# A change to a kernel

A Trainium2 kernel in raw Bass. Each change is traced through the code before it is run; then its result is given, and at the end why.

## The inputs

From the reference program:

~~~python
D_MODEL = 1024
BATCH = 1
SEQ = 256
DEPTH = 2
D_FF = 2816
RET_HEADS = 4
RET_QK_DIM = 128
RET_V_DIM = 128
RET_CHUNK = 128
MLA_HEADS = 8
MLA_NOPE = 64
MLA_ROPE = 32
MLA_V = 64
Q_LORA = 256
KV_LORA = 128
Q_BLOCK = 128
ROPE_THETA = 10000.0
EPS = 1e-6
RET_Q_W = RET_HEADS * RET_QK_DIM
RET_V_W = RET_HEADS * RET_V_DIM
IN_SPLITS = [RET_Q_W, RET_Q_W, RET_V_W, RET_V_W, Q_LORA, KV_LORA, MLA_ROPE]
IN_WIDTH = sum(IN_SPLITS)
IN_OFFSETS = list(np.cumsum(IN_SPLITS)[:-1])
MIX_WIDTH = RET_HEADS * RET_V_DIM + MLA_HEADS * MLA_V
DEPTH_2 = 1
GRID_W = 64
ATTN_HEADS = 8
ATTN_KV_HEADS = 2
GQA_GROUP = ATTN_HEADS // ATTN_KV_HEADS
HEAD_DIM = 64
ROPE_AXIS_DIM = HEAD_DIM // 2
HGRN_HEADS = 4
HGRN_DK = 128
HGRN_DV = 128
HGRN_CHUNK = 32
HGRN_SCALE = HGRN_DK ** -0.5
N_GROUPS = 4
EXPERTS_PER_GROUP = 8
N_EXPERTS = N_GROUPS * EXPERTS_PER_GROUP
TOP_K = 2
D_EXPERT = 512
ATTN_Q_W = ATTN_HEADS * HEAD_DIM
ATTN_KV_W = ATTN_KV_HEADS * HEAD_DIM
HGRN_K_W = HGRN_HEADS * HGRN_DK
def setup_inputs(seed=0):
    out = dict(first_inputs(seed))
    for name, value in second_inputs(seed + 1).items():
        if name != "x":
            out[name + "_2"] = value
    return out
def setup_inputs(seed=0):
    import zlib
    import numpy as np
    out = dict(_drawn_inputs(seed))
    spreads = {}
    factors = {'ret_head_norm': 3.318,
     'q_lat_norm': 7.483,
     'kv_lat_norm': 6.282,
     'qn_nope': 5.081,
     'qn_rope': 8.0,
     'kn_nope': 8.0,
     'kn_rope': 8.0,
     'g_mix_2': 3.902,
     'q_norm_2': 8.0,
     'k_norm_2': 8.0,
     'hgrn_norm_2': 18.97,
     'lb_fwd_2': 3.49,
     'lb_bwd_2': 3.903,
     'b_router_group_2': 30.456,
     'b_router_expert_2': 64.0,
     'g_ffn_2': 8.0,
     'w_router_group_2': 3.465,
     'w_router_expert_2': 3.402,
     'w_exp_gate_2': 3.228,
     'w_exp_up_2': 3.019,
     'w_exp_down_2': 3.013}
    for name, (base, spread) in spreads.items():
        noise = np.random.default_rng([zlib.crc32(name.encode()), seed]).standard_normal(out[name].shape)
        drawn = base * np.exp(spread * noise) if base else spread * noise
        out[name] = __import__('jax').numpy.asarray(drawn.astype(out[name].dtype))
    for name, factor in factors.items():
        out[name] = (out[name] * factor).astype(out[name].dtype)
    return out
~~~

## The kernel

This version passes the check below. Parts that the changes do not touch are left out, as marked.

~~~python
import math
from contextlib import ExitStack
import numpy as np
import concourse.bass as bass
from concourse import mybir
ACT = mybir.ActivationFunctionType
ALU = mybir.AluOpType
F32 = mybir.dt.float32
F32R = mybir.dt.float32r
I32 = mybir.dt.int32
AX = mybir.AxisListType.X
P = 128
D = 1024
S = 256
T = S // P
KC = D // P
# ... lines 17 to 32 left out
GH, GD, GC = 4, 128, 32
# ... lines 34 to 37 left out
NG, EG, NE, FE = 4, 8, 32, 512
BS = 32
Q = P // BS
MAXB = 2 * S // BS + NE
FK = FE // P
LOGITS = NG + NE
RING = 3
NORMS = ("ffn1_norm", "mix_norm", "ffn2_norm", "ffn1_norm", "mix_norm", "ffn2_norm", "g_mix_2", "g_ffn_2")
def constants():
# ... lines 47 to 62 left out
    p, k = np.arange(P)[:, None], np.arange(MAXB + 1)[None, :]
    slots = p % BS + BS * k
    ids = np.arange(NE)[None, :]
    parts = [ids - 64, BS * k, slots, BS * np.arange(1, S // BS)[None, :], ids]
    route = np.concatenate([np.broadcast_to(w, (P, w.shape[1])) for w in parts], axis=1).astype(np.float32)
    before = np.triu(np.ones((P, P)), 1)
# ... lines 69 to 74 left out
def program(nc, a, out, stages):
    with ExitStack() as ctx:
# ... lines 77 to 87 left out
        x = at("x", [P, T, D], 96)
        xn = at("xn", [P, T, D], 104)
        hboth = at("hboth", [P, KC, 2, S], 112, F32R)
        hhi, hlo = hboth[:, :, 0, :], hboth[:, :, 1, :]
        gain = at("gain", [P, D], 128)
# ... lines 93 to 185 left out
        expert_dn = [at(f"expert_dn{e}", [P, FK, D], kb + 32) for e, kb in enumerate((0, 48, 142))]
        hcol = at("hcol", [P, KC, S], 112)
        sink = at("sink", [P, D], 132)
        logits = at("logits", [P, T, LOGITS], 120)
        pick = at("pick", [P, T, 2, NE], 121)
        both = at("both", [P, T, NE], 122)
        place = at("place", [P, T, 2, NE], 122.25)
        e8 = at("e8", [P, T, NE], 122.75)
        g4 = at("g4", [P, T, 6, NG], 123)
        x8 = at("x8", [P, T, 6, EG], 123.25)
        blocks = at("blocks", [P, 3, NE], 123.75)
        fcum = at("fcum", [P, NE + 1], 125)
        cum = at("cum", [P, NE + 1], 124.25, I32)
        one = at("one", [P, T, 12], 124.5)
        diag = at("diag", [P, 8, P], 126)
        y_sb = at("y_sb", [P, D // Q], 136)
# ... lines 202 to 205 left out
        e_hidT = at("e_hidT", [P, FK, BS], 190.5)
# ... lines 207 to 211 left out
        route = at("route", [P, 2 * NE + 2 * (MAXB + 1) + S // BS - 1], 192.5)
# ... lines 213 to 216 left out
        rel = at("rel", [P, 2 * T, MAXB + 1], 202.25)
# ... lines 218 to 231 left out
        consts_loaded = sem("consts_loaded")
# ... lines 233 to 256 left out
        x_ready = sem("x_ready")
        squares_ready = sem("squares_ready")
        xn_ready = sem("xn_ready")
# ... lines 260 to 340 left out
        stored = sem("stored")
# ... lines 342 to 352 left out
        gu_landed = [sem(f"gu_landed{e}") for e in range(RING)]
        gu_rest_landed = [sem(f"gu_rest_landed{e}") for e in range(RING)]
        gu_half_done = sem("gu_half_done")
        down_landed = [sem(f"down_landed{e}") for e in range(RING)]
# ... lines 357 to 372 left out
        plan = []
        b0, m0 = 0, SLOTS - 1
        moe = stages[-1][0] == "moe"
        for st in stages[:-1] if moe else stages:
# ... lines 377 to 387 left out
        def layer(st):
            return 0 if st[0] in ("mix2", "moe") else st[1]
# ... lines 390 to 467 left out
            return (b // 2 + 1) * 16 + r * 16
        block = ctx.enter_context(nc.Block())
        @block.sync
        def _(sp):
            sp.dma_start(ident[:], a["ident"]).then_inc(x_loaded, 16)
            sp.dma_start(x[:, 0, :], a["x"][0, 0:P, :]).then_inc(x_loaded, 16)
            sp.dma_start(x[:, 1, :], a["x"][0, P:S, :]).then_inc(rest_loaded, 16)
            sp.dma_start(gcols[:], a["gcols"]).then_inc(rest_loaded, 16)
            def load_constants():
                sp.dma_start(decay[:], a["decay"]).then_inc(consts_loaded, 16)
                sp.dma_start(causal[:], a["causal"]).then_inc(consts_loaded, 16)
            def ffn_batch(i, par, cols, wait):
                _, l, n = plan[i][0]
                wg, wu, wd = (a[f"ffn{n}_w_{w}"] for w in ("gate", "up", "down"))
                for j in range(3):
                    if wait is not None:
                        sp.wait_ge(lo_ready, wait[j])
                    if j < 2:
                        src = (wg, wu)[j][l, :, bass.ds(cols * 2 * P, 2 * P)].rearrange("(k p) f -> p k f", p=P)
                        dst = raw[:, par, j, :].rearrange("p (k f) -> p k f", f=2 * P)
                    else:
                        src = wd[l, bass.ds(cols * 2 * P, 2 * P), :].rearrange("(h p) n -> p h n", p=P)
                        dst = raw[:, par, j, :].rearrange("p (h n) -> p h n", n=D)
                    sp.dma_start(dst, src).then_inc(raw_landed[par][j], 16)
            def mid_batch(i, k, wait):
                par = (plan[i][1] + k) % 2
                for j in range(3):
                    if wait is not None:
                        sp.wait_ge(lo_ready, wait[j])
                    src, n = (mid_jobs(plan[i][0][1]) if plan[i][0][0] == "mid" else mix2_jobs())[3 * k + j]
                    dst = raw[:, par, j, 0:2 * n]
                    if len(src.shape) == 3:
                        dst = dst.rearrange("p (k n) -> p k n", n=src.shape[2])
                    if len(src.shape) == 4:
                        dst = dst.rearrange("p (c k n) -> p c k n", c=src.shape[1], n=src.shape[3])
                    sp.dma_start(dst, src).then_inc(raw_landed[par][j], 16)
            for i, (st, b, m) in enumerate(plan):
                before = [None if i == 0 else last_use(i - 1, batches(i - 1) - 2 + k) for k in range(2)]
                if st[0] == "ffn":
                    for k in range(2):
                        ffn_batch(i, (b + k) % 2, k, before[k])
                        if i == k == 0:
                            load_constants()
                    ffn_batch(i, b % 2, 2, last_use(i, 0))
                    with sp.Fori(0, 4) as r:
                        for k in range(2):
                            ffn_batch(i, (b + 3 + k) % 2, r * 2 + (3 + k), [w + r * 12 for w in last_use(i, k + 1)])
                else:
                    for k in range(batches(i)):
# ... lines 517 to 523 stand in the diff
                sp.wait_ge(gu_half_done, used)
                sp.dma_start(dst[:, 0:n], src[:, 0:n]).then_inc(gu_landed[j], 16)
                sp.wait_ge(gu_done, used)
# ... lines 527 to 533 stand in the diff
                def piece(job):
                    n = 3 * ((b + job // 3) % 2) + job % 3
                    sp.wait_ge(lo_ready, mid_pos(last, job, 1) + 1)
                    t, name, o, done = (expert_gu[0], "exp_gu", n, gu_landed[0]) if n < 4 else (expert_dn[0], "exp_dn", n - 4, down_landed[0])
                    dst = t[:].rearrange("p k q n -> p (k q n)") if n < 4 else t[:].rearrange("p k n -> p (k n)")
                    c = slice(o * 2 * HALF, (o + 1) * 2 * HALF)
                    sp.dma_start(dst[:, c], a[name][0, :, c]).then_inc(
                        done if o == 0 else gu_rest_landed[0] if n == 2 else consts_loaded, 16)
                def down_part(e, j):
                    src = a["exp_dn"][e:e + 1, :, :].rearrange("e p n -> p (e n)")
                    sp.dma_start(expert_dn[j][:].rearrange("p k n -> p (k n)"), src).then_inc(down_landed[j], 16)
                def gate_up_part(e, j):
                    src = a["exp_gu"][e:e + 1, :, :].rearrange("e p n -> p (e n)")
                    dst = expert_gu[j][:].rearrange("p k q n -> p (k q n)")
                    n = KC * Q * P
                    for half, landed in enumerate((gu_landed, gu_rest_landed)):
                        c = slice(half * n, (half + 1) * n)
                        sp.dma_start(dst[:, c], src[:, c]).then_inc(landed[j], 16)
                jobs = 3 * batches(last)
                piece(jobs - 6)
                sp.wait_ge(yt_ready, 4)
                down_part(2, 2)
                for job in range(jobs - 5, jobs - 1):
                    piece(job)
                sp.wait_ge(yt_ready, 8)
                gate_up_part(2, 2)
                piece(jobs - 1)
                sp.wait_ge(x_ready, 4 * last + 4)
                gate_up_part(1, 1)
                down_part(1, 1)
                sp.wait_ge(cum_ready, 1)
                with sp.Fori(0, NE // RING - 1) as r:
                    for j in range(RING):
# ... lines 567 to 581 stand in the diff
        def _(gp):
            last_mid = None
            means = [0]
            r = small[:, 3, :]
            def rsqrt(w, y=r, c0=0):
                means[0] += 1
                gp.wait_ge(mean_ready, means[0])
                nc.gpsimd.tensor_tensor(y[:, 0:w], small[:, 1, c0:c0 + w], minus_half[:, 0:w], ALU.pow).then_inc(root_ready, 1)
            gp.dma_start(pos_i[:], a["positions"]).then_inc(tables_loaded, 16)
            gp.dma_start(freq[:], a["freq"]).then_inc(tables_loaded, 16)
            nc.gpsimd.memset(hboth[:, 0, :, :].bitcast(F32), 1.0)
            nc.gpsimd.memset(minus_half[:], -0.5).then_inc(fills_ready, 1)
            gp.wait_ge(fills_ready, 1)
            for i, (st, b, m) in enumerate(plan):
                if st[0] == "mix2":
                    gp.wait_ge(x_ready, 4 * (i - 1))
                    for dst, src in [(axial[:], a["axial"]), (lb_in[:], a["lb_cols"]), (carry[:], a["carry"]), (reach[:], a["reach"]),
                                     (g_hn[:], a["hgrn_norm_2"][0:1, :].broadcast_to([P, GD])),
                                     (g_64[:, 0, :], a["q_norm_2"][0:1, :].broadcast_to([P, AD])),
                                     (g_64[:, 1, :], a["k_norm_2"][0:1, :].broadcast_to([P, AD]))]:
                        gp.dma_start(dst, src).then_inc(m2_loaded, 16)
                    for d in range(2):
                        nc.gpsimd.memset(g_aT[d][:], 0.0).then_inc(fills_ready, 1)
                    nc.gpsimd.memset(one_col[:, 0:1], 1.0)
                    nc.gpsimd.memset(one_col[:, 1:2], math.log(0.5 * GD ** -0.5)).then_inc(fills_ready, 1)
                    gp.wait_ge(m2_loaded, 112)
                    for e in range(2):
                        weights = g_64[:, e, :].rearrange("p (o d s) -> p o d s", o=1, s=2)
                        for c, (o, k) in enumerate([(0, 0), (1, 1), (1, 0), (0, 1)]):
                            nc.gpsimd.tensor_tensor(g_tab[:, :, e, c, :], axial[:, o, :, :],
                                                    weights[:, :, :, k].broadcast_to([P, T, AD // 2]), ALU.mult).then_inc(qtab_ready, 1)
                    rsqrt(T, nr[:, 0, :])
                    rsqrt(T * GH)
                if st[0] == "ffn":
                    rsqrt(T, nr[:, 0, :])
                if st[0] == "mid":
                    if last_mid is not None:
                        gp.wait_ge(x_ready, 4 * last_mid + 4)
                    last_mid = i
                    l = st[1]
                    for dst, src in [
                        (g_ret[:], a["ret_head_norm"][l:l + 1].rearrange("a h d -> a (h d)")),
                        (g_lat[:, 0:S], a["q_lat_norm"][l:l + 1, :]), (g_lat[:, S:LAT], a["kv_lat_norm"][l:l + 1, :]),
                        (g_q[:], a["qn_rope"][l:l + 1, :]), (g_k[:], a["kn_rope"][l:l + 1, :]),
                    ]:
                        gp.dma_start(dst, src.broadcast_to([P, dst.shape[1]])).then_inc(mgain_loaded, 16)
                    for o, name in enumerate(("qn_nope", "kn_nope")):
                        gp.dma_start(gkq[0:NOPE, o:o + 1], a[name][l:l + 1, :].rearrange("o d -> d o")).then_inc(mgain_loaded, 16)
# ... lines 630 to 657 left out
            if moe:
                gp.wait_ge(msc_ready, MH * kinds("mid") + 8)
                for dst, src in [
                    (w_router[:], a["router"]),
                    (b_router[:, 0:NG], a["b_router_group_2"][0:1, :].broadcast_to([P, NG])),
                    (b_router[:, NG:], a["b_router_expert_2"][0:1, :].broadcast_to([P, NE])),
# ... lines 664 to 667 left out
                gp.dma_start(gain[:], a["g_ffn_2"][0:1, :].broadcast_to([P, D])).then_inc(tables_loaded, 16)
                rsqrt(T, nr[:, 0, :])
        @block.scalar
        def _(act):
# ... lines 672 to 684 left out
            def norm_square(i, t):
                act.wait_ge(x_ready, 4 * i + 2 * t - 2) if i else act.wait_ge(rest_loaded if t else x_loaded, 32)
# ... lines 687 to 695 left out
            def ffn(i):
# ... lines 697 to 701 left out
                def window(c, o, r, last=False):
# ... lines 703 to 711 left out
                    for j in range(2):
                        split_hi(plan[i + 1][0] if last else st, (b + k + 1) % 2, batch_value(b + k + 1, r),
# ... lines 714 to 721 left out
                for o in (20, 21):
                    window(o, o, 0, last=True)
# ... lines 724 to 853 left out
            def mixer2(i):
# ... lines 855 to 872 left out
                def factors(d):
# ... lines 874 to 879 left out
                    last = GC - 1 if d == 0 else 0
                    nc.scalar.activation(dec[:, d, :, :], g_l[d][:].rearrange("p h (n c) -> p h n c", c=GC)[:, :, :, last],
# ... lines 882 to 991 left out
                splits(46)
                turned_weights(2)
                splits(47)
                turned_weights(3)
                splits(48)
                for g in range(2):
                    high(2 + g, 2 * g, 2 * g + 2, slice(0, S), bank[2 + g])
                splits(50)
                for c in range(2):
                    for t in range(T):
                        high(4 + 2 * c + t, 4 - 4 * c, 8 - 4 * c, slice(t * P, (t + 1) * P), bank[4 + 2 * c + t])
                    splits((53, 59)[c])
            def experts(i):
                n = turned(i)
                for t in range(T):
                    act.wait_ge(x_ready, 4 * i + 2 * t - 2)
                    if t:
                        act.wait_ge(squares_ready, 2 * i + 1)
                    nc.scalar.activation(sink[:], x[:, t, :], ACT.Square, accum_out=small[:, 0, t:t + 1]).then_inc(squares_ready, 1)
                    for h in range(2 if t == 0 else 1):
                        act.wait_ge(tr_ready, n + 2 * t + h + 1)
                        nc.scalar.activation(hcol[:, 4 * h:4 * h + 4, t * P:(t + 1) * P],
                                             TR[2 * t + h][:].rearrange("p (k c) -> p k c", c=P), ACT.Copy).then_inc(hhi_ready, 1)
                act.wait_ge(logits_done, 1)
                nc.scalar.activation(logitsT[0:LOGITS, 0:P], bank[6][0:LOGITS, 0:P], ACT.Copy).then_inc(logits_copied, 1)
                act.wait_ge(root_ready, roots_by(i) + 1)
                act.wait_ge(xn_ready, T)
                for t in range(T):
                    nc.scalar.activation(xn[:, t, :], xn[:, t, :], ACT.Identity, scale=nr[:, 0, t:t + 1]).then_inc(xn_ready, 1)
                act.wait_ge(expin_ready, 1)
                nc.scalar.activation(g4[:, :, 1, :], g4[:, :, 0, :], ACT.Exp).then_inc(expout_ready, 1)
                act.wait_ge(expin_ready, 2)
                nc.scalar.activation(x8[:, :, 1, 0:1], x8[:, :, 0, 0:1], ACT.Exp).then_inc(expout_ready, 1)
                act.wait_ge(picks_ready, 2)
                for v_ in range(2):
                    for t in range(T):
                        ins = nc.scalar.activation(diag[:, 2 * (2 + v_) + t, :], ident[:], ACT.Identity, scale=one[:, t, 10 + v_:11 + v_])
                ins.then_inc(expout_ready, 1)
                for o in range(2):
                    act.wait_ge(rows_done, o + 1)
                    nc.scalar.activation(rows4[:, 2 - 2 * o:4 - 2 * o, :].rearrange("p v c -> p (v c)"), bank[7][:],
                                         ACT.Copy).then_inc(rows_ready, 1)
                act.wait_ge(cum_ready, 1)
                total = act.value_load(cum[0:1, NE:NE + 1], min_val=NE, max_val=MAXB)
                with act.Fori(0, total) as k:
                    act.wait_ge(gu_done, k + 1)
                    nc.scalar.activation(e_th[:], bank[4][:, 0:P], ACT.Tanh, scale=0.5).then_inc(eth_ready, 1)
                    act.wait_ge(ydown_done, k + 1)
                    nc.scalar.activation(y_sb[:], bank[5][:, 0:D // Q], ACT.Copy).then_inc(y_copied, 1)
# ... lines 1041 to 1046 stand in the diff
                for (s_, n0, n1) in ((sin_r, 0, RD // 2), (sin_m, RD // 2, NF)):
                    nc.scalar.activation(s_[:], ang[:, :, n0:n1], ACT.Sin).then_inc(sines_ready, 1)
                nc.scalar.preload_act_table(ACT.Tanh)
            nc.scalar.preload_act_table(ACT.Sin)
            for i, (st, b, m) in enumerate(plan):
                norm_square(i, 0)
                if i == 0:
                    norm_square(i, 1)
                norm_columns(i)
                if i == 0:
                    first_splits(0)
                    sines()
                else:
                    norm_square(i, 1)
                {"ffn": ffn, "mid": mixer, "mix2": mixer2}[st[0]](i)
            if moe:
                experts(len(plan))
        @block.vector
        def _(dve):
            steps = [0]
            roots = [0]
            def link(*ins):
                for step in ins:
                    steps[0] += 1
                    step.then_inc(dve_step, 1)
                dve.wait_ge(dve_step, steps[0])
            def split_lo(st, par, job, half, m, slot, inc=1):
                dve.wait_ge(hi_ready, m + 1)
                src = landed_view(par, st, job, half)
                nc.vector.tensor_tensor(slot_view(wlo, slot, src), src,
                                        slot_view(whi, slot, src).bitcast(F32), ALU.subtract).then_inc(lo_ready, inc)
            def first_splits(i, part):
                st, b, m = plan[i]
                for o, (job, half) in list(enumerate([(0, 0), (1, 0), (0, 1), (1, 1)]))[part]:
                    split_lo(st, b % 2, job, half, first4(m)[o], first4(m)[o], 2 if o == 1 else 1)
            def late_split(i, job):
                st, b, m = plan[i]
                split_lo(st, b % 2, job, 1, first4(m)[2 + job], first4(m)[2 + job])
            def root(means):
                means[-1].then_inc(mean_ready, 1)
                roots[0] += 1
            def rsqrt(means, w, y):
                if w <= 8:
                    root(means)
                    dve.wait_ge(root_ready, roots[0])
                    return
                link(*means)
                h, o = small[:, 1, 0:w], small[:, 4, 32:32 + w]
# ... lines 1095 to 1110 left out
            def norm_mean(i):
                dve.wait_ge(squares_ready, 2 * i + 2)
                root([mean_eps(0, T, D)])
# ... lines 1114 to 1120 left out
            def result(i, t, h):
                if i == len(plan):
                    dve.wait_ge(y_ready, ends_of(i) + 1)
                elif plan[i][0][0] == "ffn":
                    dve.wait_ge(y_ready, ends_of(i) + 2 * t + h + 1)
                elif (t, h) == (1, 0):
# ... lines 1127 to 1130 left out
            def update_row(i, scale, t):
                for h in range(2):
                    result(i, t, h)
                    by = nr[:, scale, t:t + 1] if isinstance(scale, int) else scale
                    nc.vector.scalar_tensor_tensor(x[:, t, h * 512:(h + 1) * 512], Y[2 * t + h][:], by,
                                                   x[:, t, h * 512:(h + 1) * 512],
                                                   ALU.mult, ALU.add).then_inc(x_ready, 1)
# ... lines 1138 to 1140 left out
            def ffn(i):
# ... lines 1142 to 1145 left out
                def window(c, o, last=False):
# ... lines 1147 to 1165 left out
                    for j in range(2):
                        split_lo(plan[i + 1][0] if last else st, (b + k + 1) % 2, j, o % 2,
# ... lines 1168 to 1174 left out
                for o in (20, 21):
                    window(o, o, last=True)
# ... lines 1177 to 1366 left out
            def mixer2(i):
# ... lines 1368 to 1402 left out
                def state_exponents(d):
                    last = GC - 1 if d == 0 else 0
                    dve.wait_ge(t2_ready, 3 * d + 2)
                    nc.vector.tensor_tensor(chunks(g_z[d]), column(g_l[d], last), chunks(g_z[d]), ALU.subtract).then_inc(t2_ready, 1)
# ... lines 1407 to 1424 left out
                def states(d, part):
                    dve.wait_ge(dec2_ready, d + 1)
                    dve.wait_ge(kv2_ready, 2 * d + part + 1)
                    for s_ in range(4 * part, min(4 * part + 4, NCH - 1)):
# ... lines 1429 to 1596 left out
                if not moe:
# ... lines 1598 to 1604 left out
                for t in range(T):
                    update_row(i, 0.5, t)
                    if t == 0:
                        dve.wait_ge(x_ready, 4 * i + 2)
                        nc.vector.tensor_tensor(xn[:, 0, :], x[:, 0, :], gain[:], ALU.mult).then_inc(xn_ready, 1)
            def experts(i):
                low = route[:, 0:NE]
                c = NE
                first_slot = route[:, c:c + MAXB + 1]
                c += MAXB + 1
                slot_of = route[:, c:c + MAXB + 1]
                c += MAXB + 1
                c += S // BS - 1
                ROUNDER = 1.5 * 2.0 ** 23
                iota = route[:, c:c + NE]
# ... lines 1620 to 1631 left out
                root([mean_eps(0, T, D)])
                dve.wait_ge(logits_done, 2)
                V.tensor_copy(logitsT[0:LOGITS, P:S], bank[7][0:LOGITS, 0:P]).then_inc(logits_copied, 1)
                dve.wait_ge(x_ready, 4 * i)
                V.tensor_tensor(xn[:, 1, :], x[:, 1, :], gain[:], ALU.mult).then_inc(xn_ready, 1)
# ... lines 1637 to 1642 left out
                V.memset(cum[:, 0:1].bitcast(F32), 0.0)
# ... lines 1644 to 1676 left out
                before_me = bank[5][:, 0:T * NE].rearrange("p (t n) -> p t n", t=T)
# ... lines 1678 to 1682 left out
                link(V.tensor_scalar(blocks[:, 0, :], bank[7][:, 0:NE], 1.0, (BS - 1) / 2, ALU.max, ALU.add))
                link(V.tensor_scalar(blocks[:, 1, :], blocks[:, 0, :], 1.0 / BS, ROUNDER, ALU.mult, ALU.add))
                link(V.tensor_tensor_scan(fcum[:, 1:NE + 1], blocks[:, 1, :], blocks[:, 2, :], 0.0, ALU.add, ALU.subtract))
                V.tensor_copy(cum[:, 1:NE + 1], fcum[:, 1:NE + 1]).then_inc(cum_ready, 1)
                first_block = fcum[:, 0:NE].rearrange("p (o n) -> p o n", o=1).broadcast_to([P, T, NE])
                link(V.scalar_tensor_tensor(e8[:], first_block, float(BS), bank[5][:, 0:T * NE].rearrange("p (t n) -> p t n", t=T),
                                            ALU.mult, ALU.add))
                link(V.tensor_tensor(place[:], pick[:], e8[:].rearrange("p t (o n) -> p t o n", o=1).broadcast_to([P, T, 2, NE]), ALU.mult))
                link(V.tensor_reduce(one[:, :, 2:4], place[:], AX, ALU.add))
                link(V.tensor_tensor(rel[:].rearrange("p (t e) m -> p t e m", e=2),
                                     one[:, :, 2:4].rearrange("p t (e o) -> p t e o", o=1).broadcast_to([P, T, 2, MAXB + 1]),
                                     first_slot.rearrange("p (a o m) -> p a o m", a=1, o=1).broadcast_to([P, T, 2, MAXB + 1]), ALU.subtract))
# ... lines 1695 to 1700 left out
                def slots_to_columns(value_):
                    dve.wait_ge(gathered, value_)
                    V.transpose(h_e[:].rearrange("p k s -> p (k s)"), bank[6][:, 0:D // Q]).then_inc(he_ready, 1)
# ... lines 1704 to 1709 left out
                total = dve.value_load(cum[0:1, NE:NE + 1], min_val=NE, max_val=MAXB)
# ... lines 1711 to 1725 left out
                for t in range(T):
                    dve.wait_ge(y_ready, ends_of(i) + 2 * t + 1)
                    V.tensor_copy(x[:, t, 0:512], Y[2 * t][:]).then_inc(x_ready, 1)
            def angles():
# ... lines 1730 to 1736 left out
                for part in TWO_PI:
                    link(nc.vector.scalar_tensor_tensor(ang[:], turns[:], -part, ang[:], ALU.mult, ALU.add))
# ... lines 1739 to 1762 left out
            if moe:
                experts(len(plan))
        @block.tensor
        def _(pe):
            def three(o, sh, sl, mh, ml, first, last, shared=False):
                nc.tensor.matmul(o, sh, mh, start=first, stop=False, skip_group_check=shared)
                nc.tensor.matmul(o, sh, ml, start=False, stop=False, skip_group_check=shared)
                return nc.tensor.matmul(o, sl, mh, start=False, stop=last, skip_group_check=shared)
# ... lines 1771 to 1773 left out
            def norm_columns(i):
                for g in range(2):
                    for t in range(T):
                        if i:
                            pe.wait_ge(x_ready, 4 * (i - 1) + 2 * t + g + 1)
                        elif t:
# ... lines 1780 to 1791 left out
            def ffn(i):
                st, b, m = plan[i]
                base = 22 * kind_index(i)
                def parts(slot):
# ... lines 1796 to 1798 left out
                def low_products(out_, wl, mm, used):
# ... lines 1800 to 1803 left out
                    ins.then_inc(split_used, used)
                def gate_up(o, mg, mu, sg_, su_, scale=False):
                    for e, (mm, slot) in enumerate([(mg, sg_), (mu, su_)]):
                        wh, wl = parts(slot)
# ... lines 1808 to 1814 left out
                def first_gate_up(mg, mu):
                    gate, up = ((G_[0], *parts(mg), mg, 1), (U_[0], *parts(mu), mu, 2))
# ... lines 1817 to 1823 left out
                    for out_, _, wl, mm, used in (gate, up):
                        low_products(out_, wl, mm, used)
                def down(c, o, mm, slot, first, last, used=1):
# ... lines 1827 to 1829 left out
                    for t in range(T):
                        for h in range(2):
                            ins = three(Y[2 * t + h][:], act_hi[:, o % 2, t * P:(t + 1) * P],
                                        act_lo[:, o % 2, t * P:(t + 1) * P],
                                        wh[:, h * 512:(h + 1) * 512], wl[:, h * 512:(h + 1) * 512], first, last)
                            if last:
                                ins.then_inc(y_ready, 1)
                    if not last:
                        ins.then_inc(split_used, used)
# ... lines 1839 to 1841 left out
                def chunk(c, o, first=False):
                    down(c, o, m + 3 * c, m + 3 * o, first, False)
# ... lines 1844 to 1851 left out
            def mixer(i):
                st, b, m = plan[i]
                z = kind_index(i)
                def use(ins, job, half):
                    last = (job, half) == (3 * batches(i) - 1, 1)
                    ins.then_inc(y_ready if last else split_used, 2 if (job, half) == (1, 0) else 1)
# ... lines 1858 to 1861 left out
                def linear(jobs, outs, n, part=slice(0, 4)):
                    every = [(0, 0), (1, 0), (0, 1), (1, 1)] if jobs[0] == 0 else [(j, h) for j in jobs for h in range(2)]
                    for e, (job, half) in list(enumerate(every))[part]:
# ... lines 1865 to 1914 left out
                def out_columns(job, half, sh, sl, k0, first):
                    wh, wl = split_parts(job, half, 512)
                    for kk in range(2):
                        pe.wait_ge(ymlo_ready, 4 * z + k0 + kk + 1)
                        for t in range(T):
                            c = slice(t * P, (t + 1) * P)
                            ins = three(Y[2 * t + half][:], sh[:, k0 + kk, c], sl[:, k0 + kk, c], wh[:, kk, :], wl[:, kk, :],
                                        first and kk == 0, False, True)
# ... lines 1923 to 2016 left out
                for t in range(T):
                    c = slice(t * P, (t + 1) * P)
                    for job in (16, 17):
                        for half in range(2):
# ... lines 2021 to 2029 left out
                            elif job == 17:
                                ins.then_inc(y_ready, 1)
            def mixer2(i):
                st, b, m = plan[i]
                def use(ins, job, half):
                    last = (job, half) == (3 * batches(i) - 1, 1)
                    ins.then_inc(y_ready if last else split_used, 2 if (job, half) == (1, 0) else 1)
# ... lines 2037 to 2042 left out
                def linear(jobs, outs, n, k0=0, part=slice(0, 4), shared=False, end=True):
                    every = halves_of(jobs)
                    for e, (job, half) in list(enumerate(every))[part]:
# ... lines 2046 to 2091 left out
                def chunk_products(d, part):
                    t = part if d == 0 else 1 - part
# ... lines 2094 to 2101 left out
                def across(d, part):
                    t = part if d == 0 else 1 - part
                    pe.wait_ge(dir_ready, 3 * d + 3)
                    pe.wait_ge(state_ready, 7 * d + (3, 7)[part])
                    for h in range(GH):
                        c = slice(h * GD, (h + 1) * GD)
                        for s_ in range(max(4 * part, 1), 4 * part + 4):
# ... lines 2109 to 2113 left out
                    ins.then_inc(o2_ready if d and part else inter_done, 1)
                def turn_heads():
                    pe.wait_ge(aqk_ready, 2)
                    for g, parts in enumerate((((4, 0), (0, 1)), ((1, 0), (2, 1)), ((3, 0),))):
                        for j, o in parts:
# ... lines 2119 to 2146 left out
                def gate_product(c, part):
                    linear((14 + 2 * c, 15 + 2 * c), [bank[6 + t][:] for t in range(T)], 512, part=part)
# ... lines 2149 to 2207 left out
                linear((23,), [bank[t][:] for t in range(T)], 512, k0=4, part=slice(0, 1))
                turn_weights(3)
                linear((23,), [bank[t][:] for t in range(T)], 512, k0=4, part=slice(1, 2))
# ... lines 2211 to 2221 left out
                for part in range(2):
                    pe.wait_ge(ylo_ready, 3 + part)
                    linear((24,), [bank[4 + t][:] for t in range(T)], 512, part=slice(part, part + 1))
                pe.wait_ge(mh_ready, 2)
                linear((25,), [bank[6 + t][:] for t in range(T)], 512, part=slice(0, 1))
                turn_rows(merged[0], merged_ready, 1, bank[4:6])
                linear((25,), [bank[6 + t][:] for t in range(T)], 512, part=slice(1, 2))
# ... lines 2229 to 2234 left out
                for t in range(T):
                    for c in range(2):
                        for half in range(2):
# ... lines 2238 to 2247 left out
                            elif half:
                                ins.then_inc(y_ready, 1)
            def experts(i):
                for t in range(T):
                    for h in range(2):
                        pe.wait_ge(x_ready, 4 * (i - 1) + 2 * t + h + 1)
# ... lines 2254 to 2262 left out
                        pe.wait_ge(hlo_ready, turned(i) + 1)
                    for k in range(KC):
                        ins = nc.tensor.matmul(bank[6 + t][0:LOGITS, 0:P], w_router[:, k, :], hcol[:, k, t * P:(t + 1) * P],
                                               start=k == 0, stop=k == KC - 1)
                    ins.then_inc(logits_done, 1)
                pe.wait_ge(logits_copied, 2)
                for t in range(T):
                    ins = nc.tensor.transpose(bank[4][:, t * LOGITS:(t + 1) * LOGITS], logitsT[0:LOGITS, t * P:(t + 1) * P],
                                              ident[0:LOGITS, 0:LOGITS])
                ins.then_inc(logits_done, 1)
                for t in range(T):
                    for h in range(2):
                        nc.tensor.matmul(Y[2 * t + h][:], ident[:], x[:, t, h * 512:(h + 1) * 512], start=True, stop=False,
                                         skip_group_check=True)
                def scatter(part, last):
                    for t, q_ in (((0, 0), (0, 2), (1, 1), (1, 3)), ((0, 1), (0, 3), (1, 0), (1, 2)))[part]:
                        rows_ = slice(BS * q_, BS * (q_ + 1))
                        ins = nc.tensor.matmul(Y[2 * t + q_ // 2][:, (q_ % 2) * S:(q_ % 2 + 1) * S], give[rows_, t * P:(t + 1) * P],
                                               y_sb[rows_, :], start=False, stop=last, tile_position=(BS * q_, 0),
                                               skip_group_check=True)
                        if last:
                            ins.then_inc(y_ready, 1)
                    return ins
                before, ones = square[:, 0:P], square[:, P:2 * P]
                pe.wait_ge(picks_ready, 1)
                nc.tensor.matmul(bank[5][:, 0:NE], before, both[:, 0, :], start=True, stop=True)
                nc.tensor.matmul(bank[5][:, NE:2 * NE], ones, both[:, 0, :], start=True, stop=False)
                nc.tensor.matmul(bank[5][:, NE:2 * NE], before, both[:, 1, :], start=False, stop=True).then_inc(counts_done, 1)
                nc.tensor.matmul(bank[7][:, 0:NE], ones, both[:, 0, :], start=True, stop=False)
                nc.tensor.matmul(bank[7][:, 0:NE], ones, both[:, 1, :], start=False, stop=True).then_inc(counts_done, 1)
                def rows(o):
                    nc.tensor.matmul(bank[7][:], ones, diag[:, 4 - 4 * o:8 - 4 * o, :].rearrange("p v c -> p (v c)"),
                                     start=True, stop=True).then_inc(rows_done, 1)
                def gather():
                    for t in range(T):
                        for q_ in range(Q):
                            ins = nc.tensor.matmul(bank[6][BS * q_:BS * (q_ + 1), 0:D // Q], take[:, t, :],
                                                   xn[:, t, q_ * (D // Q):(q_ + 1) * (D // Q)], start=t == 0, stop=t == 1,
                                                   tile_position=(0, BS * q_))
                    ins.then_inc(gathered, 1)
                pe.wait_ge(take_ready, 1)
                pe.wait_ge(xn_ready, 2 * T)
                gather()
                pe.wait_ge(consts_loaded, 32 + 16 * 3)
                def scatter_and_gather(k):
                    pe.wait_ge(give_ready, k + 1)
                    pe.wait_ge(y_copied, k + 1)
                    scatter(0, False).then_inc(half_given, 1)
                    pe.wait_ge(take_ready, k + 2)
# ... lines 2312 to 2318 stand in the diff
                        if c == KC // 2:
                            ins.then_inc(gu_half_done, 1)
                            if between:
                                scatter_and_gather(k)
                            if first:
                                pe.wait_ge(expout_ready, 3)
                                pe.wait_ge(cum_ready, 1)
                                rows(0)
                            pe.wait_ge(gu_rest_landed[j], landed)
                        if first and c == KC - 2:
                            pe.wait_ge(diag_ready, 1)
                            pe.wait_ge(rows_ready, 1)
                            rows(1)
                        for q_ in range(Q):
                            ins = nc.tensor.matmul(bank[4][BS * q_:BS * (q_ + 1), 0:2 * P], h_e[:, c, :], expert_gu[j][:, c, q_, :],
                                                   start=c == 0, stop=c == KC - 1, tile_position=(0, BS * q_))
                    ins.then_inc(gu_done, 1)
                    if not between:
                        scatter_and_gather(k)
                    if first:
                        pe.wait_ge(rows_ready, 2)
# ... lines 2340 to 2355 stand in the diff
                with pe.Fori(1, NE // RING) as r:
# ... lines 2357 to 2363 stand in the diff
                scatter(0, False).then_inc(half_given, 1)
                pe.wait_ge(half_given, total + 1)
                scatter(1, True)
            pe.wait_ge(fills_ready, 1)
            ones_ = hboth[:, 0, :, :].rearrange("p e c -> p (e c)").bitcast(F32)
            keep_busy(bank[1][:, 0:S], ones_[:, 0:P], ones_[:, 0:S], 4)
            pe.wait_ge(x_loaded, 32)
            nc.tensor.transpose(bank[0][:, 0:P], ident[:], ident[:]).then_inc(split_used, OPEN)
            for i, (st, b, m) in enumerate(plan):
                norm_columns(i)
                if i == 0:
                    keep_busy(bank[2][:], x[:, 0, 0:P], x[:, 0, 0:512], 3)
                {"ffn": ffn, "mid": mixer, "mix2": mixer2}[st[0]](i)
            if moe:
                experts(len(plan))
STAGES = [st for l in range(DEPTH) for st in (("ffn", l, 1), ("mid", l), ("ffn", l, 2))] + [("mix2",), ("moe",)]
def kernel(**inputs):
    import concourse.bacc as bacc
    from concourse.bass_utils import run_bass_kernel_spmd
    packed = ("w_exp_gate_2", "w_exp_up_2", "w_exp_down_2", "w_router_group_2", "w_router_expert_2")
    arrays = {k: np.ascontiguousarray(v) for k, v in inputs.items() if not k.startswith("lb_") and k not in packed}
    arrays["positions"] = np.ascontiguousarray(np.asarray(inputs["positions"])[0].reshape(T, P).T)
    bounds = np.stack([np.asarray(inputs["lb_fwd_2"]), np.asarray(inputs["lb_bwd_2"])])
    arrays["lb_cols"] = np.ascontiguousarray(bounds.reshape(2, 2, GH, GD).transpose(3, 0, 1, 2))
    gate, up, down, group, expert = (np.asarray(inputs[k])[0] for k in packed)
    gu = np.stack([w.reshape(NE, Q, KC, BS, Q, P).transpose(0, 1, 3, 2, 4, 5) for w in (gate, up)], axis=5)
    arrays["exp_gu"] = np.ascontiguousarray(gu.reshape(NE, P, 2 * KC * FE))
    arrays["exp_dn"] = np.ascontiguousarray(down.reshape(NE, Q, FK, BS, D).transpose(0, 1, 3, 2, 4).reshape(NE, P, FK * D))
    router = np.concatenate([group, expert], axis=1)
    arrays["router"] = np.ascontiguousarray(router.reshape(KC, P, LOGITS).transpose(1, 0, 2))
    norms = np.stack([np.asarray(inputs[n])[i // 3 if i < 6 else 0] for i, n in enumerate(NORMS)])
    heads = np.asarray(inputs["w_attn_branch_2"]).reshape(1, AKV, AH // AKV, AD, D)
    arrays["w_attn_branch_2"] = np.ascontiguousarray(heads.transpose(0, 2, 1, 3, 4).reshape(1, AH * AD, D))
    arrays["gcols"] = np.ascontiguousarray(norms.reshape(len(NORMS), KC, P).transpose(2, 0, 1))
    arrays.update(constants())
    nc = bacc.Bacc("TRN2", target_bir_lowering=False, num_devices=1)
    aps = {k: nc.dram_tensor(f"in_{k}", v.shape, mybir.dt.from_np(v.dtype), kind="ExternalInput").ap() for k, v in arrays.items()}
    out = nc.dram_tensor("out", (1, S, D), F32, kind="ExternalOutput").ap()
    program(nc, aps, out, STAGES)
    r = run_bass_kernel_spmd(nc, [{f"in_{k}": v for k, v in arrays.items()}], core_ids=[0])
    return r.results[0]["out"]
~~~

## The check

Each version is built for the chip and then run in the instruction-level simulator with its race detector on. The run must end, and the outputs must be finite and agree with the reference within bounds. A version can fail by a data race, a semaphore race, a deadlock, NaN or inf, wrong values, a read of memory that it has not written, or a refusal by the build. The simulator fills memory that was never written with NaN and refuses most reads of bytes that still belong to an earlier tile.

## Change 1, to the kernel above

~~~diff
--- before.py
+++ after.py
@@ -517,7 +517,7 @@
                         mid_batch(i, k, before[k] if k < 2 else last_use(i, k - 2))
                         if i == k == 0:
                             load_constants()
-            def expert(e, j, used):
+            def expert(e, j, used, parts=1):
                 src = a["exp_gu"][bass.ds(e, 1), :, :].rearrange("e p n -> p (e n)")
                 dst = expert_gu[j][:].rearrange("p k q n -> p (k q n)")
                 n = KC * Q * P
@@ -527,7 +527,10 @@
                 sp.dma_start(dst[:, n:2 * n], src[:, n:2 * n]).then_inc(gu_rest_landed[j], 16)
                 sp.wait_ge(ydown_done, used)
                 src = a["exp_dn"][bass.ds(e, 1), :, :].rearrange("e p n -> p (e n)")
-                sp.dma_start(expert_dn[j][:].rearrange("p k n -> p (k n)"), src).then_inc(down_landed[j], 16)
+                n = FK // parts * D
+                for part in range(parts):
+                    c = slice(part * n, (part + 1) * n)
+                    sp.dma_start(expert_dn[j][:].rearrange("p k n -> p (k n)")[:, c], src[:, c]).then_inc(down_landed[j], 16)
             if moe:
                 last = len(plan) - 1
                 st, b, m = plan[last]
@@ -567,15 +570,13 @@
                         expert(r * RING + (RING + j), j, sp.value_load(cum[0:1, bass.ds(r * RING + (j + 1), 1)],
                                                                        min_val=1, max_val=MAXB))
                 for e in range(NE // RING * RING, NE):
-                    expert(e, e % RING, sp.value_load(cum[0:1, e - RING + 1:e - RING + 2], min_val=1, max_val=MAXB))
+                    expert(e, e % RING, sp.value_load(cum[0:1, e - RING + 1:e - RING + 2], min_val=1, max_val=MAXB),
+                           2 if e == NE - 1 else 1)
             for t in range(T):
                 for h in range(2):
-                    if not moe:
-                        sp.wait_ge(x_ready, 4 * len(stages) - 2 * (T - 1 - t))
-                    elif h == 0:
-                        sp.wait_ge(x_ready, 4 * len(plan) + t + 1)
-                    else:
-                        sp.wait_ge(xn_ready, 2 * T + t + 1)
+                    if moe and h:
+                        continue
+                    sp.wait_ge(x_ready, 4 * len(plan) + t + 1 if moe else 4 * len(stages) - 2 * (T - 1 - t))
                     sp.dma_start(out[0, t * P:(t + 1) * P, h * 512:(h + 1) * 512], x[:, t, h * 512:(h + 1) * 512]).then_inc(stored, 16)
             sp.wait_ge(stored, 32 * T)
         @block.gpsimd
@@ -1041,6 +1042,9 @@
                 for t in range(T):
                     act.wait_ge(y_ready, ends_of(i) + 2 * t + 2)
                     nc.scalar.activation(x[:, t, 512:1024], Y[2 * t + 1][:], ACT.Copy).then_inc(xn_ready, 1)
+                for t in range(T):
+                    act.wait_ge(xn_ready, 2 * T + t + 1)
+                    act.dma_start(out[0, t * P:(t + 1) * P, 512:1024], x[:, t, 512:1024]).then_inc(stored, 16)
             def sines():
                 act.wait_ge(angles_ready, 1)
                 nc.scalar.activation(turns[:], ang[:], ACT.Sin, scale=0.5).then_inc(sines_ready, 1)
@@ -2312,7 +2316,7 @@
                     gather()
                     pe.wait_ge(half_given, k + 1)
                     scatter(1, False).then_inc(given, 1)
-                def block_of(k, j, landed, between, first=False):
+                def block_of(k, j, landed, between, first=False, last=False):
                     pe.wait_ge(gu_landed[j], landed)
                     pe.wait_ge(he_ready, k + 1)
                     for c in range(KC):
@@ -2340,16 +2344,18 @@
                     pe.wait_ge(down_landed[j], landed)
                     pe.wait_ge(ehid_ready, k + 1)
                     for c in range(FK):
+                        if last and c == FK // 2:
+                            pe.wait_ge(down_landed[j], landed + 16)
                         for q_ in range(Q):
                             ins = nc.tensor.matmul(bank[5][BS * q_:BS * (q_ + 1), 0:D // Q], e_hidT[:, c, :],
                                                    expert_dn[j][:, c, q_ * (D // Q):(q_ + 1) * (D // Q)],
                                                    start=c == 0, stop=c == FK - 1, tile_position=(0, BS * q_))
                     ins.then_inc(ydown_done, 1)
-                def expert(e, j, round_, between=False, first=False):
+                def expert(e, j, round_, between=False, first=False, last=False):
                     lo = pe.value_load(cum[0:1, bass.ds(e, 1)], min_val=0, max_val=MAXB)
                     hi = pe.value_load(cum[0:1, bass.ds(e + 1, 1)], min_val=1, max_val=MAXB)
                     with pe.Fori(lo, hi) as k:
-                        block_of(k, j, (round_ + 1) * 16, between, first)
+                        block_of(k, j, (round_ + 1) * 16, between, first, last)
                 pe.wait_ge(cum_ready, 1)
                 for j in range(RING):
                     expert(j, j, 0, first=j == 0)
@@ -2357,7 +2363,7 @@
                     for j in range(RING):
                         expert(r * RING + j, j, r)
                 for e in range(NE // RING * RING, NE):
-                    expert(e, e % RING, e // RING, between=True)
+                    expert(e, e % RING, e // RING, between=True, last=e == NE - 1)
                 total = pe.value_load(cum[0:1, NE:NE + 1], min_val=NE, max_val=MAXB)
                 pe.wait_ge(give_ready, total + 1)
                 pe.wait_ge(y_copied, total + 1)
~~~

### Trace

1. The diff, hunk by hunk.
   - SP `expert(e, j, used, parts=1)`: new parameter only.
   - SP down load: the single DMA into `expert_dn[j]` becomes `parts` DMAs over column slices. Each adds 16 to `down_landed[j]`, and `n` is rebound.
   - SP tail: expert `NE - 1` passes 2 parts. The output loop skips `h == 1` for moe and waits only on `x_ready`.
   - ACT tail: two new DMAs, `x[:, t, 512:1024]` to `out`, waiting on `xn_ready` and adding to `stored`.
   - PE `block_of`: new flag `last`.
   - PE down product: when `last and c == FK // 2`, a wait for `landed + 16` on `down_landed[j]`.
   - PE `expert` passes the flag on, and the tail loop sets it for `e == NE - 1`.

2. Slices. `FK = 512 // 128 = 4` and `D = 1024`. With `parts=1`, `n = 4096` and `c = 0:4096`, the entire row, as before. With `parts=2`, `n = 2048`, giving `c = 0:2048` and `2048:4096`. The tile is `[P, FK, D]`, so part 0 holds `expert_dn[j][:, 0:2, :]` and part 1 holds `[:, 2:4, :]`. PE reads index `c` of FK, so `c = 0, 1` need part 0 and `c = 2, 3` need part 1. `FK // 2 = 2` places the second wait correctly. The earlier `n = KC * Q * P = 4096` is used by both gate/up DMAs before the rebinding, so those slices keep their values.

3. Which slot and counts does the last expert use? `NE // RING * RING = 30`, so the tail experts are 30 (`j = 0`) and 31 (`j = 1`). Increments on `down_landed[1]`: `down_part(1, 1)` brings it to 16. `sp.Fori(0, NE // RING - 1)` has 9 trips, loading experts 4, 7, ..., 28: 32 after the first, 96 after the fifth, 160 after the last. Expert 31 then adds 16 twice: 176 and 192. PE waits `(round_ + 1) * 16` with `round_ = 31 // 3 = 10`, which is 176, then 192 at `c == 2`. Both values are reachable. If expert 31 has several blocks, later trips wait on the same reached values. There is no hang here.

4. Is the slot free when the two parts are written? SP waits `ydown_done >= cum[29]`, which counts the blocks of experts 0 to 28. Expert 28 is the last earlier user of slot 1, so its reads have finished. The same wait precedes both parts. Overwriting closes with `sp.wait_ge(ydown_done, used)`.

5. Does reaching 176 prove that part 0 has landed? The two new DMAs are
   `sp.dma_start(expert_dn[j]...[:, c], src[:, c]).then_inc(down_landed[j], 16)` for part 0 and then part 1, with no wait between them. Both can be in flight from value 160. Each spans 128 partitions, so by the Trainium skill's DMA page each can run on 16 engines, every engine adding 1 when its own share has landed. That page says completion is not FIFO per issuing engine, and that for two DMAs in flight on one semaphore the wait for the first can pass on early increments of the second.

6. Numbers for step 5. Suppose 15 engines have finished part 0 and engine 15 lags: the value is 175. Engine 0 then finishes its share of part 1: the value is 176. `pe.wait_ge(down_landed[j], landed)` passes with `landed = 176`, although the rows served by engine 15 still hold expert 28's down weights in columns 0:2048. PE then reads `expert_dn[1][:, 0, ...]` and `[:, 1, ...]`. The same-engine ordering of one engine's two increments does not help, because the wait sums over 16 engines. Only the 192 wait is a full count for everything in flight, and it stands after the matmuls for `c = 0, 1`. The wait for 176 can therefore be met by increments of either DMA.

7. Could another printed line order the two? Before the down product PE waits on `down_landed[j]` and `ehid_ready`. `ehid_ready` concerns the hidden activations, and the gate/up semaphores concern other DMAs issued earlier. The second DMA is gated by nothing that part 0 completes. No printed line closes the question.

8. Do older waits have the same shape? `x_loaded` takes ident and `x` and is waited at 32, the full total. `m2_loaded` takes 7 DMAs and is waited at 112. `gu_landed[j]` and `gu_rest_landed[j]` are separate for the two halves. Successive loads of one ring slot are separated by `gu_half_done`, `gu_done` and `ydown_done`, whose PE increments follow the wait for the previous load. The startup `piece` jobs divide their counts among `gu_landed[0]`, `gu_rest_landed[0]`, `down_landed[0]` and `consts_loaded`, the last waited at 80 with all three late pieces included. The partial wait on a shared in-flight count is new.

9. Output on ACT. `xn_ready` receives T from DVE, T from the scaling activations, and then one per copy of `Y[2 * t + 1]`: 5 and 6. The DMA for `t` waits `2 * T + t + 1`, so 5 and 6, which ACT's own copies supply in FIFO order. The source bytes `x[:, t, 512:1024]` have been written once that count is reached. The wait stands after both copies, so ACT never waits on an instruction it has yet to issue. ACT is a legal HWDGE issuer, and the transfer is fp32 SBUF to DRAM.

10. Output on SP. For moe, `h == 0` waits `4 * len(plan) + t + 1`, supplied by the DVE copies of `Y[2 * t]`. SP stores columns 0:512 and ACT columns 512:1024, so the four destinations are disjoint. `stored` receives 2 DMAs from SP and 2 from ACT: 64 in total, equal to `32 * T`. SP waits only for that total, so the mixture of issuers on `stored` is harmless. The removed `xn_ready` wait goes with the transfer that moved to ACT.

11. Weighing. The output move, the slice arithmetic, slot reuse and final counts hold. The remaining fault is the 176 wait of expert 31 on `down_landed[1]`, which two unordered DMAs can satisfy. No count falls short, so a deadlock is not expected. Values could even come out right on a favourable schedule. A race detector that follows semaphore increments should object to the ambiguous wait before the possible stale read of `expert_dn[1]` becomes visible. The forecast is a semaphore race, with some doubt as to whether the detector treats two DMAs on one SP queue as ordered.

Verdict before the run: it fails with a semaphore race (chance of passing: 22 in 100).

### Result

The version failed with a semaphore race.

~~~text
SemaphoreRace: PE (I-9730) waits for semaphore $239 down_landed1 >= 176, which can be met by SP (I-841) (incremented it to 176) and also by SP (I-842) (incremented it to 192): on hardware the wait may pass after either.
~~~

## Trying a fix

Steps 5 and 6 found it: PE's wait for `down_landed1 >= 176` counts part 0, SP's I-841, yet part 1, I-842, ending at 192, is ordered after neither. Part 1 needs another semaphore; `consts_loaded` is quiescent at 80, and reusing it allocates none.

~~~diff
--- before.py
+++ after.py
@@ -531,5 +531,6 @@
                 for part in range(parts):
                     c = slice(part * n, (part + 1) * n)
-                    sp.dma_start(expert_dn[j][:].rearrange("p k n -> p (k n)")[:, c], src[:, c]).then_inc(down_landed[j], 16)
+                    sp.dma_start(expert_dn[j][:].rearrange("p k n -> p (k n)")[:, c], src[:, c]).then_inc(
+                        consts_loaded if part else down_landed[j], 16)
             if moe:
                 last = len(plan) - 1
@@ -2346,5 +2347,5 @@
                     for c in range(FK):
                         if last and c == FK // 2:
-                            pe.wait_ge(down_landed[j], landed + 16)
+                            pe.wait_ge(consts_loaded, 32 + 16 * 4)
                         for q_ in range(Q):
                             ins = nc.tensor.matmul(bank[5][BS * q_:BS * (q_ + 1), 0:D // Q], e_hidT[:, c, :],
~~~

`down_landed[1]` ends at 176, met only by part 0. Part 1 raises `consts_loaded` from 80 to 96, which PE awaits before `c == 2`. PE's wait for 80 precedes the `ydown_done` counts that admit this load, so older increments are complete and ordered first. The risk is a left-out use of `consts_loaded` that breaks the total of 80, or a hidden fault in the moved output stores; both seem unlikely. Chance of passing: 88 in 100.

The patched version passed the check.

The run confirms that parts 0 and 1 no longer share a count; the patched version was not run on a chip. This cures the fault, adds no order beyond the split and keeps both halves of the change. It gives up generality: 32 + 16 * 4 fits one second part, and with `parts` above 2 later parts would share `consts_loaded` again. That left-out lines leave its total at 80 was assumed. The output hunks were not tested alone.

## Why change 1 failed

The deciding rule is in the Trainium skill's DMA page: a DMA's 16 increments come from engines that finish independently, so increments of a later DMA in flight can complete an earlier one's count. On a chip, the matmuls for `c = 0, 1` could read expert 28's leftover rows in columns 0:2048. Before the change, each load of `expert_dn[1]` was one DMA, and the slot's next load waited for `ydown_done`.

The trace in hindsight. Steps 5 and 6 decided it, on the counts of step 3; these hold. Step 8 is loose on `x_loaded`, which takes ident and only `x[:, 0, :]`, while `x[:, 1, :]` goes to `rest_loaded`. The result settles the doubt in step 11: at this wait for 176 the checker does not treat the increments on `down_landed1` of these two DMAs, issued in turn by SP, as ordered. The trace named no second fault, and the patched version keeps the ACT output DMAs and the shared `stored` unchanged. The deciding steps rest on printed lines; the base counts of `x_ready` and `xn_ready` in steps 9 and 10 assume that left-out lines add nothing else.

To carry over. When one DMA is split so that a consumer can start on the first part, check that no wait for a partial count stands on a semaphore that a later part also increments, unless the later part's increments are ordered after that wait or after the increments that it counts.
